# A change to a kernel

A Trainium2 kernel in raw Bass. Each change is traced through the code before it is run; then its result is given, and at the end why.

## The inputs

From the reference program:

~~~python
D_MODEL = 1024
BATCH = 1
SEQ = 256
DEPTH = 2
N_META = 16
BLOCK = 128
PAD = BLOCK - N_META
ROPE_THETA = 10000.0
NORM_EPS = 1e-6
MASK_VALUE = -1e30
MLA_HEADS = 8
MLA_Q_LORA = 256
MLA_KV_LORA = 128
MLA_NOPE = 64
MLA_ROPE = 32
MLA_V = 64
MLA_QK = MLA_NOPE + MLA_ROPE
SB_HEADS = 8
SB_HEAD_DIM = 64
DIFF_HEADS = 4
DIFF_HEAD_DIM = 64
DIFF_V_DIM = 2 * DIFF_HEAD_DIM
N_BRANCHES = 3
MLA_OUT = MLA_HEADS * MLA_V
SB_OUT = SB_HEADS * SB_HEAD_DIM
DIFF_QK = DIFF_HEADS * 2 * DIFF_HEAD_DIM
DIFF_OUT = DIFF_HEADS * DIFF_V_DIM
BRANCH_WIDTH = MLA_OUT + SB_OUT + DIFF_OUT
D_FF = 4 * D_MODEL
IN_SIZES = (MLA_Q_LORA, MLA_KV_LORA, MLA_ROPE,
            SB_OUT, SB_OUT, SB_OUT,
            DIFF_QK, DIFF_QK, DIFF_OUT,
            N_BRANCHES * D_MODEL)
IN_COLS = sum(IN_SIZES)
GRID_W = 64
CTX_LEN = 256
N_MIXERS = 4
MIX_RET, MIX_NAT, MIX_POOL, MIX_SWA = 0, 1, 2, 3
N_RET = len(range(MIX_RET, DEPTH, N_MIXERS))
N_NAT = len(range(MIX_NAT, DEPTH, N_MIXERS))
def setup_inputs(seed=0):
    out = dict(first_inputs(seed))
    for name, value in second_inputs(seed + 1).items():
        if name != "x":
            out[name + "_2"] = value
    return out
def setup_inputs(seed=0):
    import zlib
    import numpy as np
    out = dict(_drawn_inputs(seed))
    spreads = {}
    factors = {'ln1_g': 2.728,
     'mla_cq_norm_g': 8.0,
     'mla_ckv_norm_g': 8.0,
     'mla_q_norm_g': 8.0,
     'mla_k_norm_g': 8.0,
     'diff_q_norm_g': 5.307,
     'diff_k_norm_g': 5.942,
     'diff_lambda': 3.595,
     'diff_out_norm_g': 5.27,
     'gate_b': 8.0,
     'b_mod_2': 8.0,
     'norm_g_2': 8.0,
     'ret_gn_g_2': 8.0,
     'nat_rpb_2': 64.0,
     'final_norm_g_2': 8.575}
    for name, (base, spread) in spreads.items():
        noise = np.random.default_rng([zlib.crc32(name.encode()), seed]).standard_normal(out[name].shape)
        drawn = base * np.exp(spread * noise) if base else spread * noise
        out[name] = jnp.asarray(drawn.astype(out[name].dtype))
    for name, factor in factors.items():
        out[name] = (out[name] * factor).astype(out[name].dtype)
    return out
~~~

## The kernel

This version passes the check below. Parts that the changes do not touch are left out, as marked.

~~~python
from contextlib import ExitStack, contextmanager
import math
import numpy as np
import concourse.bass as bass
from concourse import mybir
F32 = mybir.dt.float32
F32R = mybir.dt.float32r
ACT = mybir.ActivationFunctionType
ALU = mybir.AluOpType
AX = mybir.AxisListType.X
P = 128
D = 1024
NC = D // P
NX, NM, NCTX = 256, 16, 256
T1 = NX + NM
T2 = NX + NCTX
# ... lines 17 to 28 left out
RAW, AHEAD, BANKS = 4, 3, 4
# ... lines 30 to 61 left out
    at = (0,) + cuts + (n,)
# ... lines 63 to 68 left out
class Count:
    def __init__(self):
        self.static, self.reg, self.per, self.entry = 0, None, 0, 0
    def add(self, n=1):
        self.static += n
# ... lines 74 to 76 left out
    def slot(self, n, ahead=0):
        assert self.reg is None or self.per % n == 0
        return (self.static + ahead) % n
    def round(self, n):
        s = self.static // n
        return s if self.reg is None or not self.per else self.reg * (self.per // n) + s
class Lane:
# ... lines 84 to 87 left out
    def count(self, sem):
        return self.seen.setdefault(sem.name, Count())
    def take(self, sem, n=1, lag=0):
        c = self.count(sem)
        c.add(n)
        if c.reg is not None or c.static > lag:
            self.eng.wait_ge(sem, c.value(lag))
    def settle(self, sem):
        c = self.count(sem)
        if c.reg is not None or c.static:
            self.eng.wait_ge(sem, c.value())
# ... lines 99 to 111 left out
def build_program(nc, t):
    ctx = ExitStack()
    with ctx:
# ... lines 115 to 131 left out
        sq = sb("sq", 2 * T2)
        tmp = sb("tmp", 2 * T2)
# ... lines 134 to 144 left out
        def ar(name, at, floats, dt=F32):
# ... lines 146 to 192 left out
        bank_free = [sem(f"bank_evacuated{i}") for i in range(BANKS)]
# ... lines 194 to 202 left out
        part_d, part_hi, part_lo = (sem(n) for n in ("hidden_ready", "hidden_hi_ready", "hidden_lo_ready"))
# ... lines 204 to 220 left out
        n_panels = t["panels"].shape[0]
        def width1(layer):
            return NX if layer == DEPTH - 1 else T1
        def wait_tiles(lane):
            for b in range(BANKS):
                k = (lane.tile.static - b + BANKS - 1) // BANKS
                if k > 0:
                    lane.eng.wait_ge(bank_free[b], k)
# ... lines 229 to 231 left out
        def _(sp):
# ... lines 233 to 235 left out
            for s in range(2):
                sp.dma_start(raw[:, s * PW:(s + 1) * PW], t["panels"][s, :, :]).then_inc(landed[s], 16)
            sp.dma_start(con[:, C_ROW:C_N], t["con"][:, C_ROW:C_N]).then_inc(tables_in, 16)
            for s in range(2, RAW):
                sp.dma_start(raw[:, s * PW:(s + 1) * PW], t["panels"][s, :, :]).then_inc(landed[s], 16)
            trips = n_panels // RAW - 1
            with sp.Fori(0, trips) as i:
                for s in range(RAW):
                    sp.wait_ge(panel_done, i * RAW + (s + 1))
                    sp.dma_start(raw[:, s * PW:(s + 1) * PW],
                                 t["panels"][bass.ds(i * RAW + (RAW + s), 1), :, :].rearrange("a p n -> p (a n)")).then_inc(landed[s], 16)
            for s in range(n_panels % RAW):
                sp.wait_ge(panel_done, trips * RAW + s + 1)
                sp.dma_start(raw[:, s * PW:(s + 1) * PW], t["panels"][(trips + 1) * RAW + s, :, :]).then_inc(landed[s], 16)
# ... lines 250 to 254 left out
        def _(pool):
# ... lines 256 to 259 left out
            def mod_group(g, last=False):
# ... lines 261 to 268 left out
                for q in range(4):
# ... lines 270 to 275 left out
                    for k in range(2):
                        if q or k:
                            step(mprod[:, :], w[k], c[0][k], ALU.mult)
                            step(acc[0], acc[0], mprod[:, :], ALU.add)
                        else:
                            step(acc[0], w[0], c[0][0], ALU.mult)
                    for k in range(2):
                        step(w[k], w[k], c[1][k], ALU.mult)
# ... lines 284 to 316 left out
        def _(pe):
# ... lines 318 to 323 left out
            def panel():
                s = lane.panel.slot(RAW)
# ... lines 326 to 329 left out
            def new_bank():
                b, r = lane.tile.slot(BANKS), lane.tile.round(BANKS)
                if not isinstance(r, int) or r > 0:
                    pe.wait_ge(bank_free[b], r)
# ... lines 334 to 353 left out
            def tiles(n, x_hi, x_lo, T, w, first=False, mod_at=(), mod_first=False):
                if mod_first:
                    mod_group()
                for i, (_, count) in enumerate(parts(n, mod_at)):
                    if i:
                        mod_group()
                    tiles_run(count, x_hi, x_lo, T, w, first and i == 0)
            def tiles_run(n, x_hi, x_lo, T, w, first):
                if first:
# ... lines 363 to 395 left out
            def stats_first(T):
                lane.take(acc_ready, NC - 2)
                for i, c0 in enumerate(NORM_TILES[T]):
                    pe.matmul(bank(6, i, i + 1), tmp[:, c0:c0 + P], ones[:, 0:1], start=(i == 0), stop=False)
            def stats_last(T):
                lane.take(sq_ready, NC)
                for i, c0 in enumerate(NORM_TILES[T]):
                    last = pe.matmul(bank(6, i, i + 1), sq[:, T2 + c0:T2 + c0 + P], ones[:, 0:1], start=False, stop=(i == len(NORM_TILES[T]) - 1))
                last.then_inc(stat_done, 1)
                for i, c0 in enumerate(NORM_TILES[T]):
                    lane.take(diag_ready)
                    last = pe.matmul(bank(5, c0, c0 + P), ones, sq[:, i * P:(i + 1) * P], start=True, stop=True)
# ... lines 408 to 430 left out
            def low_rank_sums():
                lane.take(low_sq)
                for c in range(3):
                    z = C_ROW + 31 - c // 2
                    last = pe.matmul(bank(4, 0, T1, 0, 2), con[:, z:z + 2], sq[:, c * T1:(c + 1) * T1], start=(c == 0), stop=(c == 2))
# ... lines 436 to 458 left out
            def units():
                us = ([(qm, i, MQK, i) for i in range(MH)] + [(km, i, MQK, MH + i) for i in range(MH)]
                      + [(dfq, i, P, 16 + 2 * i) for i in range(4)] + [(dfk, i, P, 24 + 2 * i) for i in range(4)])
                for u, (tens, i, rows, r) in enumerate(us):
# ... lines 463 to 465 left out
                    pe.matmul(bank(6, 0, T1, 0, UR), con[0:rows, z + 31 - r:z + 31 - r + UR], sq[0:rows, (u % 3) * T1:(u % 3 + 1) * T1], start=(u == 0), stop=(u == len(us) - 1))
                    lane.take(u_x)
                    lane.take(u_rot, lag=2)
# ... lines 469 to 471 left out
                lane.settle(u_rot)
# ... lines 473 to 506 left out
            for layer in range(DEPTH):
                tiles(12, xhi, xlo, T1, T1, first=True, mod_first=layer > 0)
# ... lines 509 to 538 left out
                def stick_scores(hh):
                    a, p0, w0 = hh % 2, 64 * (hh % 2), hh // 2 * T1
                    if hh >= 2:
                        pe.wait_ge(arg_ready, lane.count(arg_ready).static - 1)
# ... lines 543 to 553 left out
                for hh in range(SH):
# ... lines 555 to 563 left out
                    lane.count(arg_ready).add()
# ... lines 565 to 579 left out
                lane.count(sc_used).add(MH)
# ... lines 581 to 617 left out
                residual_tiles(NC, mhi, mlo, T, T1, ready=part_lo)
                tiles(FF1, xhi, xlo, T, T1, first=True, mod_at=MOD_TILES, mod_first=True)
                residual_tiles(FF1, fhi, flo, T, T1, norm=T1 if layer < DEPTH - 1 else T2, mod_after=MOD_FF, ready=part_lo)
            def swiglu_pe(T, norm=None, mod=False, mod_after=()):
                tiles(2 * FF2, xhi, xlo, T, T2, first=True, mod_at=MOD_TILES2 if mod else (), mod_first=mod)
                residual_tiles(FF2, ghi, glo, T, T2, norm=norm, mod_after=mod_after, ready=part_lo)
            def block2():
                swiglu_pe(T2, mod=True, mod_after=MOD_FF2)
                tiles(16, xhi, xlo, T2, T2, first=True, mod_first=True)
# ... lines 627 to 638 left out
                for r in range(RH):
# ... lines 640 to 656 left out
                    for c in range(4):
# ... lines 658 to 660 left out
                        last = pe.matmul(bank(7), ones, sq[:, (c % 2) * T2:(c % 2) * T2 + T2], start=(c == 0), stop=(c == 3))
# ... lines 662 to 664 left out
                residual_tiles(16, rhi, rlo, T2, T2, mod_after=MOD_RET, ready=part_lo)
                swiglu_pe(T2, mod=True, mod_after=MOD_FF3)
                swiglu_pe(T2)
                tiles(8, xhi, xlo, NX, T2, first=True)
# ... lines 669 to 705 left out
        def _(act):
            lane = Lane(act)
            def split():
                if lane.split.reg is None and lane.split.static >= n_panels:
                    return
                s = lane.split.slot(RAW)
                act.wait_ge(landed[s], (lane.split.round(RAW) + 1) * 16)
# ... lines 713 to 720 left out
            def panels(n, body=None, extra=(), tiles_each=1, first=0):
                trips, rest = divmod(n, 4)
                if trips:
                    with lane.loop(trips, [(lane.panel, 4), (lane.split, 4), (lane.tile, 4 * tiles_each)] + [(lane.count(s), 4 * k) for s, k in extra]) as i:
                        for j in range(4):
                            next_panel()
                            if body:
                                body(i * 4 + (first + j))
                            lane.tile.add(tiles_each)
                for j in range(rest):
                    next_panel()
                    if body:
                        body(first + trips * 4 + j)
                    lane.tile.add(tiles_each)
            def col(tens, i, w, n):
                return tens[:, i * w:i * w + n] if isinstance(i, int) else tens[:, bass.ds(i * w, n)]
            def evacuated():
                act.wait_ge(bank_free[lane.tile.slot(BANKS)], lane.tile.round(BANKS) + 1)
            def squares(m, T):
                if m >= 3:
                    lane.take(acc_ready)
                act.activation(sq[:, (m % 2) * T2:(m % 2) * T2 + T] if m else tmp[:, 0:T], h[:, m * T2:m * T2 + T], ACT.Square).then_inc(sq_ready, 1)
            def root(T):
                lane.count(acc_ready).add()
# ... lines 745 to 747 left out
            def norm(T, shifts=None, mod=False, then=None):
# ... lines 749 to 753 left out
                for c in range(NC):
                    lane.take(nx_ready)
                    if shifts is None:
                        act.activation(xhi[:, c * w:c * w + T], tmp[:, (c % 2) * T2:(c % 2) * T2 + T], ACT.Copy).then_inc(nhi_ready, 1)
                    else:
                        segs = shifts(c)
                        for c0, n, sh in segs:
                            last = act.activation(xhi[:, c * w + c0:c * w + c0 + n], tmp[:, (c % 2) * T2 + c0:(c % 2) * T2 + c0 + n], ACT.Identity, bias=sh)
# ... lines 762 to 786 left out
            for layer in range(DEPTH):
# ... lines 788 to 790 left out
                panels(12)
                wait_tiles(lane)
                act.activation(sq[:, 0:3 * T1], cqkv[:, :], ACT.Square).then_inc(low_sq, 1)
                panels(4, tiles_each=0)
# ... lines 795 to 797 left out
                panels(8)
                panels(4, tiles_each=0)
                lane.tile.add(len(QT) + 1)
                wait_tiles(lane)
                for i in range(2 * MH + 3):
                    lane.take(up_done)
                    b = lane.tile.slot(BANKS)
                    if i % 2 == 0:
                        if i < MH:
                            act.activation(qm[0:MQK, i * T1:(i + 1) * T1], bank(b, 0, T1, 0, MQK), ACT.Copy).then_inc(bank_free[b], 1)
                        elif i < 2 * MH:
                            j = i - MH
                            act.activation(km[0:MNOPE, j * T1:(j + 1) * T1], bank(b, 0, T1, 0, MNOPE), ACT.Copy).then_inc(bank_free[b], 1)
                        else:
                            j = i - 2 * MH
                            n = QT[j][1]
                            act.activation(vm[0:n, j * 512:(j + 1) * 512], bank(b, 0, 512, 0, n), ACT.Copy).then_inc(bank_free[b], 1)
# ... lines 815 to 820 left out
                for u in range(-1, len(src)):
                    if u + 1 < len(src):
# ... lines 823 to 826 left out
                        act.activation(sq[0:rows, a * T1:(a + 1) * T1], tens[0:rows, i * T1:(i + 1) * T1], ACT.Square).then_inc(u_sq, 1)
# ... lines 828 to 842 left out
                def latent_hi(hh):
                    p0, c = 64 * (hh % 2), hh // 2
                    b = lane.tile.slot(BANKS)
# ... lines 846 to 859 left out
                def softplus(hh):
# ... lines 861 to 864 left out
                    for v, w_ in zip(zs, ls):
                        act.activation(w_, v, ACT.Abs).then_inc(astep, 1)
                    lane.take(astep, 2)
                    for w_ in ls:
                        act.activation(w_, w_, ACT.Exp, scale=-1.0).then_inc(astep, 1)
                    lane.take(astep, 2)
                    for w_ in ls:
                        last = act.activation(w_, w_, ACT.Ln, bias=1.0)
                    last.then_inc(ln_ready, 1)
                def gate(i):
                    next_panel()
                    b = lane.tile.slot(BANKS)
                    g = layer * PL + P_GB
                    tens, at = gate_at(i)
                    act.activation(tens[:, at:at + T], bank(b, 0, T), ACT.Identity, bias=par[:, g + i:g + i + 1]).then_inc(bank_free[b], 1)
                    lane.tile.add()
                softplus(0)
                for hh in range(SH):
                    z = (hh % 2) * 1312
                    lane.take(arg_ready)
                    act.activation(att[:, z:z + 384], att[:, z:z + 384], ACT.Exp)
                    act.activation(att[0:16, z + 384:z + 656], att[0:16, z + 384:z + 656], ACT.Exp).then_inc(stick_ready, 1)
                    if hh + 1 < SH:
                        softplus(hh + 1)
                    lane.take(o_ready)
                    p0, c, b = 64 * (hh % 2), 4 + hh // 2, lane.tile.slot(BANKS)
                    act.activation(ohi[p0:p0 + 64, c * T1:(c + 1) * T1], bank(b, 0, T1, p0, p0 + 64), ACT.Copy).then_inc(ohi_ready, 1)
                    lane.tile.add()
                    for i in range(SG):
                        gate(hh * SG + i)
                    lane.tile.add(hh in MOD_STICK)
                lane.take(lam_ps)
                act.activation(sm[:, 42:44], bank(7, 0, 2), ACT.Exp).then_inc(lam_e, 1)
                def diff_exps(hh):
                    for a in range(2):
                        exps((hh % 2) * 864 + a * 432, (hh % 2) * 2 + a)
                diff_exps(0)
                for hh in range(DH):
                    if hh + 1 < DH:
                        diff_exps(hh + 1)
                    lane.take(pt_ready)
                    act.activation(att[:, 1728:1728 + 384], bank(6, 0, 384), ACT.Copy).then_inc(ptc_ready, 1)
                    act.activation(att[0:16, 1728 + 384:1728 + 656], bank(7, 0, 272, 0, 16), ACT.Copy).then_inc(ptm_ready, 1)
                    lane.take(o_ready)
                    b = lane.tile.slot(BANKS)
                    act.activation(dsq[:, hh * T1:(hh + 1) * T1], bank(b, 0, T1), ACT.Square).then_inc(do_sq, 1)
                    act.activation(dout[:, hh * T1:(hh + 1) * T1], bank(b, 0, T1), ACT.Copy).then_inc(bank_free[b], 1)
                    lane.tile.add(1 + (hh in MOD_DIFF))
                lane.take(do_ps)
                act.activation(rs[0:DH, 0:T1], bank(4, 0, T1, 0, DH), ACT.Sqrt, bias=eps[0:DH, 0:1], scale=1.0 / P).then_inc(do_rs, 1)
                act.preload_act_table(ACT.Sigmoid)
                for hh in range(DH):
                    lane.take(do_out)
                    c = 8 + hh
                    act.activation(ohi[:, c * T1:(c + 1) * T1], dout[:, hh * T1:(hh + 1) * T1], ACT.Copy).then_inc(ohi_ready, 1)
                wait_tiles(lane)
                for mp in range(NC // 2):
                    v = gates[:, :].rearrange("p (b c n) -> p b c n", b=2, c=NC)[:, :, 2 * mp:2 * mp + 2, 0:T]
                    for br in range(2):
                        act.activation(v[:, br], v[:, br], ACT.Sigmoid)
                    for m in (2 * mp, 2 * mp + 1):
                        tens, at = gate_at(2 * NC + m)
                        last = act.activation(tens[:, at:at + T], tens[:, at:at + T], ACT.Sigmoid)
                    last.then_inc(gate_ready, 1)
                for mp in range(NC // 2):
                    for br in range(3):
                        next_panel()
                        lane.tile.add(2)
                    for j in range(2):
# ... lines 934 to 939 stand in the diff
                    b = lane.tile.slot(BANKS)
                    v = tmp[:, (b % 2) * T2:(b % 2) * T2 + T]
                    act.activation(v, bank(b, 0, T), ACT.Relu).then_inc(bank_free[b], 1)
                def hidden_hi(i):
# ... lines 944 to 956 stand in the diff
                residual(FF1, T, T1 if layer < DEPTH - 1 else T2, MOD_FF)
                if layer + 1 < DEPTH:
                    load_up(layer + 1)
            def shifts(layer, j, T):
                def of(c):
                    at = layer * 2 * MODT + ((j * 3) * NC + c) * 2
                    return [(s * NX, NX, modv[:, at + s:at + s + 1]) for s in range(T // NX)]
                return of
            def swiglu(layer, j, T, norm_=None, mod=False, mod_after=()):
                norm(T, shifts(layer, j, T), mod, then=ACT.Silu)
                def pair(i):
                    next_panel()
                    b = lane.tile.slot(BANKS)
                    act.activation(tmp[:, (b // 2) * T2:(b // 2) * T2 + T], bank(b, 0, T), ACT.Silu).then_inc(bank_free[b], 1)
                    lane.tile.add()
                    next_panel()
                    evacuated()
                    lane.tile.add()
                    act.activation(col(ghi, i, T2, T), sq[:, (b // 2) * T2:(b // 2) * T2 + T], ACT.Copy).then_inc(part_hi, 1)
                for part, (at, n) in enumerate(parts(2 * FF2, MOD_TILES2 if mod else ())):
                    lane.tile.add(part > 0)
                    with lane.loop(n // 4, [(lane.panel, 4), (lane.split, 4), (lane.tile, 4)]) as i:
                        pair(i * 2 + at // 2)
                        pair(i * 2 + (at // 2 + 1))
                residual(FF2, T, norm_, mod_after)
            def block2():
                lane.take(mod2_ready)
                swiglu(0, 0, T2, None, True, MOD_FF2)
                act.dma_start(rtab[:, :], t["rtab"]).then_inc(rtab_in, 16)
                norm(T2, shifts(0, 1, T2), mod=True)
                act.activation(sm[:, 0:8], par[:, P_DEC:P_DEC + 2 * RH], ACT.Abs).then_inc(astep, 1)
                lane.take(astep)
                act.activation(sm[:, 8:16], sm[:, 0:8], ACT.Exp, scale=-1.0).then_inc(dk_e, 1)
                def qk_copy(i0):
                    def body(i):
                        b = lane.tile.slot(BANKS)
                        hd, c = divmod(i, 2)
                        act.activation(qk2[:, (hd * 4 + i0 + c) * T2:(hd * 4 + i0 + c + 1) * T2], bank(b), ACT.Copy, scale=1.0 if i0 == 0 else RQK ** -0.5).then_inc(bank_free[b], 1)
                    return body
                for i0 in (0, 2):
                    for i in range(8):
                        next_panel()
                        qk_copy(i0)(i)
                        lane.tile.add()
                for g in range(4):
                    for _ in range(3):
                        next_panel()
                    def evacuate():
                        for tt in range(4):
                            b = lane.tile.slot(BANKS)
                            if tt % 2 == 0:
                                act.activation(v2[:, tt * 2048 + g * 512:tt * 2048 + (g + 1) * 512], bank(b), ACT.Copy).then_inc(bank_free[b], 1)
                            lane.tile.add()
                    next_panel(evacuate)
                act.wait_ge(rtab_in, 16)
                def decay(r):
# ... lines 1013 to 1015 left out
                    act.activation(tmp[:, 0:512], rtab[:, R_G:R_G + 512], ACT.Exp, scale=sm[:, 36 + r:37 + r]).then_inc(r_e, 1)
                decay(0)
                for r in range(RH):
                    if r + 1 < RH:
                        decay(r + 1)
                    for c in range(4):
                        b = lane.tile.slot(BANKS)
                        lane.take(r_o)
                        act.activation(qk2[:, (r * 4 + c) * T2:(r * 4 + c + 1) * T2], bank(b), ACT.Copy).then_inc(bank_free[b], 1)
                        lane.tile.add()
                    for c in range(4):
                        lane.take(r_cen)
                        lane.take(r_var, lag=2)
                        act.activation(sq[:, (c % 2) * T2:(c % 2) * T2 + T2], qk2[:, (r * 4 + c) * T2:(r * 4 + c + 1) * T2], ACT.Square).then_inc(r_sq, 1)
# ... lines 1030 to 1034 left out
                def silu_gate(i):
                    b = lane.tile.slot(BANKS)
                    act.activation(tmp[:, (b % 2) * T2:(b % 2) * T2 + T2], bank(b), ACT.Silu).then_inc(bank_free[b], 1)
                    lane.take(part_d)
                    act.activation(col(rhi, i, T2, T2), sq[:, (b % 2) * T2:(b % 2) * T2 + T2], ACT.Copy).then_inc(part_hi, 1)
                act.preload_act_table(ACT.Silu)
                for i, (at, n) in enumerate(parts(16, MOD_TILES_G)):
                    lane.tile.add(i > 0)
                    panels(n, silu_gate, extra=((part_d, 1),), first=at)
# ... lines 1044 to 1049 left out
                def q_copy(i):
                    b = lane.tile.slot(BANKS)
                    act.activation(col(qn, i, NX, NX), bank(b, 0, NX), ACT.Copy, scale=64 ** -0.5).then_inc(bank_free[b], 1)
                panels(8, q_copy)
                def k_copy(i):
                    b = lane.tile.slot(BANKS)
                    act.activation(col(kn, i, T2, T2), bank(b), ACT.Copy).then_inc(bank_free[b], 1)
                panels(8, k_copy)
                for g in range(2):
                    for _ in range(3):
                        next_panel()
                    def evacuate():
                        for tt in range(4):
                            b = lane.tile.slot(BANKS)
                            if tt % 2 == 0:
                                act.activation(vn[:, tt * D + g * 512:tt * D + (g + 1) * 512], bank(b), ACT.Copy).then_inc(bank_free[b], 1)
# ... lines 1066 to 1101 left out
        def _(dve):
# ... lines 1103 to 1106 left out
            def split():
                if lane.split.reg is None and lane.split.static >= n_panels:
                    return
                s = lane.split.slot(RAW)
# ... lines 1111 to 1119 left out
            def panels(n, body=None, extra=(), tiles_each=1, first=0, before=None):
                def one(i):
                    next_panel(before and (lambda: before(i)))
                    if body:
                        body(i)
                    lane.tile.add(tiles_each)
                trips, rest = divmod(n, 4)
                if trips:
                    with lane.loop(trips, [(lane.panel, 4), (lane.split, 4), (lane.tile, 4 * tiles_each)] + [(lane.count(s), 4 * k) for s, k in extra]) as i:
                        for j in range(4):
                            one(i * 4 + (first + j))
                for j in range(rest):
                    one(first + trips * 4 + j)
            def col(tens, i, w, n):
                return tens[:, i * w:i * w + n] if isinstance(i, int) else tens[:, bass.ds(i * w, n)]
            def own(b):
                dve.wait_ge(bank_free[b], lane.tile.round(BANKS) + 1)
            def inverse_roots(T):
# ... lines 1138 to 1141 left out
                for i in range(n):
                    dve.tensor_scalar(sq[:, i * P:(i + 1) * P], con[:, C_ID:C_ID + P], sm[:, 52 + i:53 + i], None, ALU.mult).then_inc(diag_ready, 1)
                lane.take(rs_spread)
            def norm(T, gains, w, shifts=None, mod=False):
                mod_tile = mod and take_mod_tile()
                inverse_roots(T)
                def low(c):
                    lane.take(nhi_ready)
                    v = tmp[:, (c % 2) * T2:(c % 2) * T2 + T]
# ... lines 1151 to 1157 left out
                for c in range(NC):
                    if c >= 2:
                        lane.take(nlo_ready)
                    for c0, n, g in gains(c):
                        last = dve.scalar_tensor_tensor(tmp[:, (c % 2) * T2 + c0:(c % 2) * T2 + c0 + n], h[:, c * T2 + c0:c * T2 + c0 + n], g, bank(5, c0, c0 + n), ALU.mult, ALU.mult)
# ... lines 1163 to 1169 left out
            def accumulate(m, T):
                lane.take(sq_ready, 2 if m == 1 else 1)
                if m > 1:
                    lane.settle(acc_ready)
                dve.tensor_tensor(tmp[:, 0:T], tmp[:, 0:T], sq[:, (m % 2) * T2:(m % 2) * T2 + T], ALU.add).then_inc(acc_ready, 1)
                lane.count(acc_ready).add()
            def take_mod_tile():
                tile = lane.count(mod_done).static, lane.tile.slot(BANKS)
                lane.count(mod_done).add()
                lane.tile.add()
                return tile
            def mod_evacuate(g, b):
                dve.wait_ge(mod_done, g + 1)
                bm = par[:, P_BMOD + 4 * g:P_BMOD + 4 * g + 4].unsqueeze(2).broadcast_to([P, 4, 2])
                dve.tensor_tensor(modv[:, 8 * g:8 * g + 8].rearrange("p (m s) -> p m s", s=2),
                                  bank(b, 0, 8).rearrange("p (m s) -> p m s", s=2), bm, ALU.add).then_inc(bank_free[b], 1)
            def mod_tiles():
                mod_evacuate(*take_mod_tile())
            def residual(K, T, update, norm_=None, mod_after=()):
                norm_ = T if norm_ is None else norm_
                for m, (ends, inside) in enumerate(residual_tiles_of(K)):
# ... lines 1191 to 1200 left out
                    b = lane.tile.slot(BANKS)
# ... lines 1202 to 1206 left out
                if norm_:
                    lane.count(sq_ready).add()
            def add1(m, b, T):
                dve.tensor_tensor(h[:, m * T2:m * T2 + T], h[:, m * T2:m * T2 + T], bank(b, 0, T), ALU.add).then_inc(bank_free[b], 1)
# ... lines 1211 to 1223 left out
            def copy(dst, b, scale=None, p0=0, p1=P, n=T1):
                if scale is None:
                    dve.tensor_copy(dst, bank(b, 0, n, p0, p1)).then_inc(bank_free[b], 1)
                else:
                    dve.tensor_scalar(dst, bank(b, 0, n, p0, p1), scale, None, ALU.mult).then_inc(bank_free[b], 1)
# ... lines 1229 to 1233 left out
            lane.count(sq_ready).add()
# ... lines 1235 to 1238 left out
            for layer in range(DEPTH):
# ... lines 1240 to 1242 left out
                for i in range(12):
                    next_panel()
                    b = lane.tile.slot(BANKS)
# ... lines 1246 to 1254 left out
                for v, after in ((vs, True), (vd, False)):
                    for _ in range(4):
                        next_panel()
                    for i, (c0, n) in enumerate(QT):
                        copy(v[0:n, i * 512:(i + 1) * 512], lane.tile.slot(BANKS), None, 0, n, 512)
                        lane.tile.add()
                    if after:
                        lane.take(low_rs)
                        dve.reciprocal(rs[0:2, 0:T1], rs[0:2, 0:T1]).then_inc(low_inv, 1)
                        for i in range(8):
                            next_panel()
                            dst = dfq if i < 4 else dfk
                            copy(dst[:, (i % 4) * T1:(i % 4 + 1) * T1], lane.tile.slot(BANKS))
                            lane.tile.add()
                        lane.take(low_b)
                        for c in range(3):
                            g = L + (P_CQ + c if c < 2 else P_CKV)
                            v_ = cqkv[:, c * T1:(c + 1) * T1]
                            last = dve.scalar_tensor_tensor(v_, v_, par[:, g:g + 1], bank(6 + c // 2, 0, T1), ALU.mult, ALU.mult)
# ... lines 1274 to 1277 left out
                for i in range(2 * MH + 3):
                    lane.take(up_done)
                    b = lane.tile.slot(BANKS)
# ... lines 1281 to 1293 left out
                for u, (tens, i, rows) in enumerate(src):
# ... lines 1295 to 1297 left out
                    rot = tmp[0:rows, a * T2:a * T2 + T1]
                    lane.take(u_ps)
                    dve.tensor_tensor(rot, bank(4 + a, 0, T1, 0, rows), con[0:rows, ss:ss + T1], ALU.mult).then_inc(u_rot, 1)
                    dve.tensor_tensor(x, x, con[0:rows, cc:cc + T1], ALU.mult).then_inc(dstep, 1)
# ... lines 1302 to 1308 left out
                for u, (tens, i, rows) in enumerate(src):
                    x = tens[0:rows, i * T1:(i + 1) * T1]
                    lane.take(u_b)
                    dve.tensor_tensor(x, x, bank(4 + u % 2, 0, T1, 0, rows), ALU.mult).then_inc(u_out, 1)
                step(dve.memset(sm[:, 12:24], 1.0))
                def latent_lo(hh):
                    p0, c = 64 * (hh % 2), hh // 2
                    b = lane.tile.slot(BANKS)
                    lane.take(ohi_ready)
                    dve.tensor_tensor(olo[p0:p0 + 64, c * T1:(c + 1) * T1], bank(b, 0, T1, p0, p0 + 64), ohi[p0:p0 + 64, c * T1:(c + 1) * T1].bitcast(F32), ALU.subtract).then_inc(bank_free[b], 1)
# ... lines 1319 to 1321 left out
                def latent_probs(hh):
                    a = hh % 3
                    softmax_scales(a)
                    for i, (c0, n, rows) in enumerate(TILES3):
                        v = att[0:rows, a * 432 + c0:a * 432 + c0 + n]
                        last = dve.tensor_scalar(v, v, sm[0:rows, 24 + 3 * a + i:25 + 3 * a + i], None, ALU.mult)
# ... lines 1328 to 1343 left out
                def stick_in(hh):
# ... lines 1345 to 1349 left out
                    for c0, n, rows in ((0, 384, P), (384, 272, 16)):
                        w_ = att[0:rows, z + 656 + c0:z + 656 + c0 + n]
                        last = dve.scalar_tensor_tensor(w_, att[0:rows, z + c0:z + c0 + n], 0.0, w_, ALU.max, ALU.add)
                    last.then_inc(soft_ready, 1)
                stick_in(0)
                for hh in range(SH):
# ... lines 1356 to 1362 left out
                    p0, c, b = 64 * a, 4 + hh // 2, lane.tile.slot(BANKS)
                    dve.tensor_tensor(olo[p0:p0 + 64, c * T1:(c + 1) * T1], bank(b, 0, T1, p0, p0 + 64), ohi[p0:p0 + 64, c * T1:(c + 1) * T1].bitcast(F32), ALU.subtract).then_inc(bank_free[b], 1)
# ... lines 1365 to 1373 left out
                dve.tensor_tensor(sm[0:64, 40:42], lam2[:, :, 0:1].rearrange("p a b -> p (a b)"), lam2[:, :, 1:2].rearrange("p a b -> p (a b)"), ALU.mult).then_inc(lam_prod, 1)
# ... lines 1375 to 1380 left out
                for hh in range(DH):
                    if hh + 1 < DH:
                        if hh:
                            dve.wait_ge(pt_ready, lane.count(pt_ready).static + hh)
# ... lines 1385 to 1387 left out
                    step(dve.tensor_scalar(sm[:, 27 + 3 * a:30 + 3 * a], sm[:, 27 + 3 * a:30 + 3 * a], sm[:, 44:45], None, ALU.mult))
                    for i, (c0, n, rows) in enumerate(TILES3):
                        v = att[0:rows, at + 432 + c0:at + 432 + c0 + n]
                        last = dve.tensor_scalar(v, v, sm[0:rows, 27 + 3 * a + i:28 + 3 * a + i], None, ALU.mult)
                    step(last)
                    for i, (c0, n, rows) in enumerate(TILES3):
                        v, w_ = att[0:rows, at + c0:at + c0 + n], att[0:rows, at + 432 + c0:at + 432 + c0 + n]
                        last = dve.scalar_tensor_tensor(v, v, sm[0:rows, 24 + 3 * a + i:25 + 3 * a + i], w_, ALU.mult, ALU.subtract)
                    last.then_inc(p_ready, 1)
                    lane.tile.add()
                    if hh in MOD_DIFF:
                        mod_tiles()
                lane.count(pt_ready).add(DH)
                step(dve.tensor_scalar(sm[:, 45:46], par[:, L + P_DO:L + P_DO + 1], 1.0 - lam_init, None, ALU.mult))
                wait_tiles(lane)
                lane.take(do_rs)
                dve.reciprocal(rs[0:DH, 0:T1], rs[0:DH, 0:T1]).then_inc(do_inv, 1)
                for hh in range(DH):
                    v = dout[:, hh * T1:(hh + 1) * T1]
                    lane.take(do_b)
                    dve.scalar_tensor_tensor(v, v, sm[:, 45:46], bank(4 + hh, 0, T1), ALU.mult, ALU.mult).then_inc(do_out, 1)
                for hh in range(DH):
                    c = 8 + hh
                    v = dout[:, hh * T1:(hh + 1) * T1]
                    lane.take(ohi_ready)
                    dve.tensor_tensor(olo[:, c * T1:(c + 1) * T1], v, ohi[:, c * T1:(c + 1) * T1].bitcast(F32), ALU.subtract).then_inc(olo_ready, 1)
                T = width1(layer)
                wait_tiles(lane)
                def merged_lo(mp):
                    for j in range(2):
                        m, at = 2 * mp + j, (mp % 2 * 2 + j) * T1
                        lane.take(part_hi)
                        dve.tensor_tensor(mlo[:, m * T1:m * T1 + T], mrg[:, at:at + T], mhi[:, m * T1:m * T1 + T].bitcast(F32), ALU.subtract).then_inc(part_lo, 1)
                    lane.count(part_lo).add(2)
                for mp in range(NC // 2):
                    lane.take(gate_ready)
                    for br in range(3):
                        def products():
                            for j in range(2):
                                tens, at = gate_at(br * NC + 2 * mp + j)
                                b, gate = lane.tile.slot(BANKS, j), tens[:, at:at + T]
                                dst = gate if br else mrg[:, (mp % 2 * 2 + j) * T1:(mp % 2 * 2 + j) * T1 + T]
                                dve.tensor_tensor(dst, gate, bank(b, 0, T), ALU.mult).then_inc(bank_free[b], 1)
                        if br == 0:
                            lane.settle(part_lo)
                        next_panel(products)
                        lane.tile.add(2)
                        wait_tiles(lane)
                        if br:
                            for j in range(2):
                                tens, at = gate_at(br * NC + 2 * mp + j)
                                dst = mrg[:, (mp % 2 * 2 + j) * T1:(mp % 2 * 2 + j) * T1 + T]
                                ins = dve.tensor_tensor(dst, dst, tens[:, at:at + T], ALU.add)
                                if br == 1:
                                    step(ins)
                                else:
                                    ins.then_inc(part_d, 1)
                        elif mp:
                            merged_lo(mp - 1)
                merged_lo(NC // 2 - 1)
# ... lines 1448 to 1473 stand in the diff
                wait_tiles(lane)
            def mod_at(layer, j, kind):
                return layer * 2 * MODT + (j * 3 + kind) * NC * 2
            def gains2(layer, j, T):
                at = (layer * 3 + j) * NC * 2
                return lambda c: [(s * NX, NX, gsc[:, at + 2 * c + s:at + 2 * c + s + 1]) for s in range(T // NX)]
            def shifts(layer, j, T):
                at = mod_at(layer, j, 0)
                return lambda c: [(s * NX, NX, modv[:, at + 2 * c + s:at + 2 * c + s + 1]) for s in range(T // NX)]
            def add2(layer, j):
                at = mod_at(layer, j, 2)
                def update(m, b, T):
                    for s in range(T // NX):
                        x = h[:, m * T2 + s * NX:m * T2 + (s + 1) * NX]
                        last = dve.scalar_tensor_tensor(x, bank(b, s * NX, (s + 1) * NX), modv[:, at + 2 * m + s:at + 2 * m + s + 1], x, ALU.mult, ALU.add)
                    last.then_inc(bank_free[b], 1)
                return update
            def swiglu(layer, j, T, norm_=None, mod=False, mod_after=()):
                norm(T, gains2(layer, j, T), T2, shifts(layer, j, T), mod)
                def pair(i):
                    next_panel()
                    a = lane.tile.slot(BANKS)
                    v, w_ = tmp[:, (a // 2) * T2:(a // 2) * T2 + T], sq[:, (a // 2) * T2:(a // 2) * T2 + T]
                    own(a)
                    lane.tile.add()
                    b = lane.tile.slot(BANKS)
                    def gated():
                        lane.settle(part_lo)
                        dve.tensor_tensor(w_, v, bank(b, 0, T), ALU.mult).then_inc(bank_free[b], 1)
                    next_panel(gated)
                    own(b)
                    lane.tile.add()
                    lane.take(part_hi)
                    dve.tensor_tensor(col(glo, i, T2, T), w_, col(ghi, i, T2, T).bitcast(F32), ALU.subtract).then_inc(part_lo, 1)
                    lane.count(part_lo).add()
                for part, (at, n) in enumerate(parts(2 * FF2, MOD_TILES2 if mod else ())):
                    if part:
                        mod_tiles()
                    with lane.loop(n // 4, [(lane.panel, 4), (lane.split, 4), (lane.tile, 4), (lane.count(part_hi), 2), (lane.count(part_lo), 2)]) as i:
                        pair(i * 2 + at // 2)
                        pair(i * 2 + (at // 2 + 1))
                lane.settle(part_lo)
                residual(FF2, T, add2(layer, j), norm_, mod_after)
                wait_tiles(lane)
            def block2():
                def modulations(layer):
                    for j in range(3):
                        at = (layer * 3 + j) * NC
                        sc, ga = mod_at(layer, j, 1), mod_at(layer, j, 2)
                        g3 = par[:, P_NG + at:P_NG + at + NC].unsqueeze(2).broadcast_to([P, NC, 2])
                        dst = gsc[:, 2 * at:2 * at + 2 * NC].rearrange("p (c s) -> p c s", s=2)
                        last = dve.scalar_tensor_tensor(dst, modv[:, sc:sc + 2 * NC].rearrange("p (c s) -> p c s", s=2), 1.0, g3, ALU.add, ALU.mult)
                        if j != 1:
                            last = dve.tensor_scalar(modv[:, ga:ga + 2 * NC], modv[:, ga:ga + 2 * NC], 0.5, None, ALU.mult)
                    last.then_inc(mod2_ready, 1)
                    lane.take(mod2_ready)
# ... lines 1530 to 1537 left out
                step(dve.tensor_tensor(sm[:, 8:16], sm[:, 8:16], sm[:, 16:24], ALU.mult))
                step(dve.tensor_tensor(sm[:, 16:24], sm[:, 8:16], sm[:, 8:16], ALU.mult))
                step(dve.memset(sm[:, 24:32], 1.0 / 17))
                for k in (15, 13, 11, 9, 7, 5, 3, 1):
                    step(dve.tensor_tensor(sm[:, 24:32], sm[:, 24:32], sm[:, 16:24], ALU.mult))
                    step(dve.tensor_scalar(sm[:, 24:32], sm[:, 24:32], 1.0 / k, None, ALU.add))
                step(dve.tensor_tensor(sm[:, 24:32], sm[:, 24:32], sm[:, 8:16], ALU.mult))
                step(dve.tensor_scalar(sm[:, 32:40], dc, 0.0, None, ALU.min))
                step(dve.scalar_tensor_tensor(sm[:, 32:40], sm[:, 24:32], -2.0, sm[:, 32:40], ALU.mult, ALU.add))
# ... lines 1547 to 1550 left out
                for g in range(4):
                    for _ in range(3):
                        next_panel()
                    def evacuate():
                        for tt in range(4):
                            b = lane.tile.slot(BANKS)
# ... lines 1557 to 1566 left out
                    t1, t2_ = two(tmp[:, 0:512]), two(tmp[:, 512:1024])
                    dve.tensor_tensor(t1, x2, si, ALU.mult).then_inc(dstep, 1)
                    dve.tensor_tensor(t2_, x1, si, ALU.mult).then_inc(dstep, 1)
                    lane.take(dstep, 2)
                    dve.tensor_tensor(x1, x1, co, ALU.mult).then_inc(dstep, 1)
                    dve.tensor_tensor(x2, x2, co, ALU.mult).then_inc(dstep, 1)
# ... lines 1573 to 1576 left out
                def decay_args(r):
                    step(dve.tensor_scalar(dec[:, 0:512], rtab[:, R_B:R_B + 512], sm[:, 36 + r:37 + r], None, ALU.mult))
                    dve.scalar_tensor_tensor(dec[:, 0:512], rtab[:, R_A:R_A + 512], sm[:, 32 + r:33 + r], dec[:, 0:512], ALU.mult, ALU.add).then_inc(r_arg, 1)
                decay_args(0)
                def decayed(r):
                    lane.take(r_e)
                    step(dve.tensor_tensor(dec[:, 512:1024], dec[:, 512:1024], tmp[:, 0:512], ALU.add))
                    lane.take(r_s)
                    for i in range(3):
                        last = dve.tensor_tensor(prb[:, i * 512:(i + 1) * 512], bank(4 + i), dec[:, (i % 2) * 512:(i % 2) * 512 + 512], ALU.mult)
# ... lines 1587 to 1591 left out
                for r in range(RH):
# ... lines 1593 to 1595 left out
                    for c in range(4):
                        dve.scalar_tensor_tensor(o_(c), bank(7), -1.0 / RV, o_(c), ALU.mult, ALU.add).then_inc(r_cen, 1)
# ... lines 1598 to 1602 left out
                    for c in range(4):
                        g = P_GN + r * 4 + c
                        last = dve.scalar_tensor_tensor(o_(c), o_(c), par[:, g:g + 1], rs[:, :], ALU.mult, ALU.mult)
                    last.then_inc(r_gn, 1)
                lane.take(r_gn, RH)
                def gated(i):
                    b = lane.tile.slot(BANKS)
                    v, w_ = tmp[:, (b % 2) * T2:(b % 2) * T2 + T2], sq[:, (b % 2) * T2:(b % 2) * T2 + T2]
                    dve.wait_ge(bank_free[b], lane.tile.round(BANKS) + 1)
                    lane.settle(part_lo)
                    dve.tensor_tensor(w_, v, col(qk2, i, T2, T2), ALU.mult).then_inc(part_d, 1)
                    lane.take(part_hi)
                    dve.tensor_tensor(col(rlo, i, T2, T2), w_, col(rhi, i, T2, T2).bitcast(F32), ALU.subtract).then_inc(part_lo, 1)
                    lane.count(part_lo).add()
                for i, (at, n) in enumerate(parts(16, MOD_TILES_G)):
                    if i:
                        mod_tiles()
                    panels(n, gated, extra=((part_hi, 1), (part_lo, 1)), first=at)
                lane.settle(part_lo)
# ... lines 1622 to 1627 left out
                panels(16)
                for g in range(2):
                    for _ in range(3):
                        next_panel()
                    def evacuate():
                        for tt in range(4):
                            b = lane.tile.slot(BANKS)
# ... lines 1635 to 1655 left out
                for u in range(2 * NH):
# ... lines 1657 to 1660 left out
                    dve.tensor_scalar(v, v, sm[:, 6 + a:7 + a], None, ALU.mult).then_inc(n_p, 1)
# ... lines 1662 to 1672 left out
                for m in range(NC):
                    x = h[:, m * T2:m * T2 + NX]
                    dve.scalar_tensor_tensor(x, x, par[:, P_FG + m:P_FG + m + 1], bank(5, 0, NX), ALU.mult, ALU.mult).then_inc(fin_ready, 1)
# ... lines 1676 to 1794 left out
def layouts(a):
# ... lines 1796 to 1799 left out
    return {
        "panels": all_panels(a),
# ... lines 1802 to 1819 left out
~~~

## The check

Each version is built for the chip and then run in the instruction-level simulator with its race detector on. The run must end, and the outputs must be finite and agree with the reference within bounds. A version can fail by a data race, a semaphore race, a deadlock, NaN or inf, wrong values, a read of memory that it has not written, or a refusal by the build. The simulator fills memory that was never written with NaN and refuses most reads of bytes that still belong to an earlier tile. The race detector takes semaphore waits and drains, with what follows from them, as order. Queue order serves between TensorE's matmuls and transposes, except in the row-tile case below; on another engine it does not order a compute instruction's write after an earlier compute instruction's read, whatever the distance. It also counts as data races, when nothing orders them, two engines on one PSUM bank and 32-partition quadrant, reads included; two matmuls from different row tiles of one tiling mode into one bank and quadrant; and two Pool instructions in which different Q7 cores both read or both write the same 16 partitions, the cores being counted from each operand's start partition. A wait on an engine's compute instruction covers its earlier compute instructions. Most reads of SBUF or PSUM bytes last written under another tensor's name are refused, padding included.

## Change 1, to the kernel above

~~~diff
--- before.py
+++ after.py
@@ -934,6 +934,7 @@
                         m = 2 * mp + j
                         lane.take(part_d)
                         act.activation(mhi[:, m * T1:m * T1 + T], mrg[:, (mp % 2 * 2 + j) * T1:(mp % 2 * 2 + j) * T1 + T], ACT.Copy).then_inc(part_hi, 1)
+                lane.count(part_lo).add(NC)
                 residual(NC, T)
                 norm(T, mod=True)
                 def relu(i):
@@ -944,13 +945,22 @@
                     b = lane.tile.slot(BANKS, -1)
                     lane.take(part_d)
                     act.activation(col(fhi, i, T1, T), sq[:, (b % 2) * T2:(b % 2) * T2 + T], ACT.Copy).then_inc(part_hi, 1)
-                def relu_and_hi(i):
+                def squared(i):
+                    b = lane.tile.slot(BANKS)
+                    act.wait_ge(bank_free[b], lane.tile.round(BANKS) + 1)
+                    lane.take(part_lo, lag=2)
+                    act.activation(sq[:, (b % 2) * T2:(b % 2) * T2 + T], tmp[:, (b % 2) * T2:(b % 2) * T2 + T], ACT.Square).then_inc(part_d, 1)
+                def first_hidden(i):
+                    relu(i)
+                    squared(i)
+                def next_hidden(i):
                     relu(i)
                     hidden_hi(i - 1)
+                    squared(i)
                 for i, (at, n) in enumerate(parts(FF1, MOD_TILES)):
                     lane.tile.add(i > 0)
-                    panels(1, relu, first=at)
-                    panels(n - 1, relu_and_hi, extra=((part_d, 1),), first=at + 1)
+                    panels(1, first_hidden, extra=((part_lo, 1),), first=at)
+                    panels(n - 1, next_hidden, extra=((part_d, 1), (part_lo, 1)), first=at + 1)
                     hidden_hi(at + n - 1)
                 if layer == DEPTH - 1:
                     act.wait_ge(ctx_in, 16)
@@ -1448,26 +1458,19 @@
                 residual(NC, T, add1)
                 wait_tiles(lane)
                 norm(T, lambda c: [(0, T, par[:, L + P_LN2 + c:L + P_LN2 + c + 1])], T1, mod=True)
-                def squared(i):
-                    b = lane.tile.slot(BANKS)
-                    v, w_ = tmp[:, (b % 2) * T2:(b % 2) * T2 + T], sq[:, (b % 2) * T2:(b % 2) * T2 + T]
-                    dve.wait_ge(bank_free[b], lane.tile.round(BANKS) + 1)
-                    lane.settle(part_lo)
-                    dve.tensor_tensor(w_, v, v, ALU.mult).then_inc(part_d, 1)
                 def hidden_lo(i):
                     b = lane.tile.slot(BANKS, -1)
                     w_ = sq[:, (b % 2) * T2:(b % 2) * T2 + T]
                     lane.take(part_hi)
                     dve.tensor_tensor(col(flo, i, T1, T), w_, col(fhi, i, T1, T).bitcast(F32), ALU.subtract).then_inc(part_lo, 1)
                     lane.count(part_lo).add()
-                def squared_and_lo(i):
-                    squared(i)
+                def earlier_lo(i):
                     hidden_lo(i - 1)
                 for i, (at, n) in enumerate(parts(FF1, MOD_TILES)):
                     if i:
                         mod_tiles()
-                    panels(1, squared, first=at)
-                    panels(n - 1, squared_and_lo, extra=((part_hi, 1), (part_lo, 1)), first=at + 1)
+                    panels(1, first=at)
+                    panels(n - 1, earlier_lo, extra=((part_hi, 1), (part_lo, 1)), first=at + 1)
                     hidden_lo(at + n - 1)
                 lane.settle(part_lo)
                 residual(FF1, T, add1, T1 if layer < DEPTH - 1 else T2, MOD_FF)
~~~

### Trace

1. Hunks in order.
 - ACT, after the merge loop: `lane.count(part_lo).add(NC)` adds 8 to ACT's own count of `part_lo`. No instruction is emitted.
 - ACT, hidden layer: a new `squared(i)` waits on `bank_free[b]` and on `part_lo` with `lag=2`, reads `tmp`, writes `sq` and increments `part_d`. `first_hidden` and `next_hidden` call it, and `extra` gains `(part_lo, 1)`.
 - DVE: its `squared` goes, with its `bank_free` wait, its `lane.settle(part_lo)` and its `part_d` increment. `hidden_lo` stays, now called by `earlier_lo`.

2. Is the count right? DVE's `merged_lo` increments `part_lo` twice for each of 4 values of mp, so 8 = NC per layer. The first `lane.take(part_lo, lag=2)` in layer 0 raises ACT's count to 9 and waits for 7. For tile i the wait is 7+i. `hidden_lo(k)` brings the semaphore to 9+k, so 7+i means that `hidden_lo(i-2)` has finished. With FF1 = D_FF/128 = 32, layer 0 ends at 40. Layer 1 adds 8, and its first wait is 47 of an actual 48. The count matches in both layers.

3. Does the dynamic loop keep it? `panels(n - 1, ...)` runs trips of 4 and names `(part_lo, 1)`, so 4 per trip, which equals the four takes in a trip. `part_d` is taken once per body by `hidden_hi(i - 1)` and is listed too. `panels(1, ...)` has `divmod(1, 4)` = (0, 1), so its `extra` is unused and the static take counts. The body of `Count.value` is left out; the arguments are consistent.

4. Deadlock? For tile 5, ACT does relu(5), then hidden_hi(4), then squared(5), which needs lo(3). DVE issues lo(3) in the body of tile 4, after its panel step. Lo(3) needs part_hi(3), made by ACT in the body of tile 4, before squared(4). Hidden_hi(4) needs part_d(4) from ACT's squared(4), an earlier instruction of the same queue. No cycle appears, and none appears at the start: squared(0) and squared(1) ask for 7 and 8, both met by the merge.

5. Is `tmp` safe on ACT? relu(i) writes the half that squared(i-2) read. Before relu(i), hidden_hi(i-2), in the body of i-1, waited on `part_d` from squared(i-2). The read therefore finished first. squared(i) reads relu(i)'s output, and its `bank_free` wait with `round + 1` is the completion of that relu. Both close. The operands are SBUF to SBUF on ScalarE with Square, a legal form already used in `squares`.

6. Is `sq` safe inside one part? Slots are `b % 2` and each tile advances `lane.tile` by one. If tile 0 has b = 1, tiles 0, 1, 2, 3 use halves 1, 0, 1, 0. squared(2) rewrites the half that hidden_hi(0) and hidden_lo(0) read. Its wait is 9, which is lo(0) complete, and lo(0) itself waited for hidden_hi(0). In a middle trip, squared(i) against lo(i-2) has the same form. Lag 2 suits two halves that alternate strictly.

7. Do they alternate strictly between parts? At each cut ACT runs `lane.tile.add(i > 0)` to skip the modulation tile, which PE makes by `mod_group()` in `tiles` and DVE evacuates by `mod_tiles()`. Take the cut at tile a, with tile a-1 in bank 0. The modulation tile takes bank 1 and tile a takes bank 2. Halves: a-1 uses 0 % 2 = 0, and a uses 2 % 2 = 0. Tile a-2 in bank 3 used half 1. So squared(a) overwrites the half of tile a-1, not of tile a-2.

8. What does squared(a) wait for? `part_lo` >= 7+a, which is lo(a-2). The reader of the overwritten half is DVE's `hidden_lo(a - 1)`, called as `hidden_lo(at + n - 1)` after the earlier part; it brings `part_lo` to 8+a. The wait is one short of it. The removed DVE line `lane.settle(part_lo)` had waited for every earlier lo, so the skipped bank did no harm there.

9. Does another path order lo(a-1) before squared(a)?
 - ACT's own earlier read is covered: hidden_hi(a-1) precedes relu(a), and the wait on relu's `bank_free` covers earlier ACT instructions. That says nothing of DVE.
 - relu(a) needs PE's tile a. PE's `new_bank` waits for bank 2's previous user, tile a-3, freed by ACT's relu. The modulation tile uses bank 1 and waits for a-2's successor in rotation, also freed by ACT or long past.
 - DVE evacuates the modulation tile after lo(a-1), but tile a lies in another bank and does not need that evacuation.
 - PE's panel for tile a needs DVE's split, and the split runs ahead (`AHEAD` is 3), so in DVE's panel step of about tile a-3, before lo(a-1). The inside of `next_panel` is left out, yet a split ahead cannot carry an order from a later instruction.
 No printed line orders the pair.

10. Does a cut exist? The value of `MOD_TILES` is left out. The code passes it as `mod_at` with `mod_first=True`, and loops over `parts(FF1, MOD_TILES)` with `if i: mod_tiles()` and `lane.tile.add(i > 0)`. `at = (0,) + cuts + (n,)` makes one part per cut plus one. These lines serve only if at least one cut exists, which is likely.

11. Remaining places. `part_d` passes from DVE increments (8 in the merge) to ACT ones; ACT has already waited for all 8, so the later waits are met only by its own squares. DVE's dropped `bank_free` wait protected a `tmp` read that DVE no longer makes. DVE's lo(i) reads `sq` written by ACT, ordered through part_hi: hidden_hi(i) had waited for part_d(i).

12. Weighing: values, counts and progress hold. The fault is at each cut: ACT's squared(a) writes the `sq` half that DVE's hidden_lo(a-1) reads, with a wait that covers only lo(a-2). Once the detector compares the accesses, this is a write after read on two engines with nothing between. Wrong values would be only a consequence. The forecast is a data race, with the omitted cut list as the remaining doubt.

Verdict before the run: it fails with a data race (chance of passing: 9 in 100).

### Result

The version failed with a data race.

~~~text
RaceCondition: Single-core race (core 0)
WRITE(sq_56) without proper synchronization with prior op READ(sq_56) which is DVE instruction #588, but this WRITE is only synchronized with DVE instructions through #587.
Prior Instruction I-20614 : DVE TensorTensor wait:S[hidden_hi_ready]>=24 out=[dt.float32r@flo_93_set+4080:[[8704, 128], [1, 272]]] in=[dt.float32@sq_56_set+512:[[1024, 128], [1, 272]], dt.float32@fhi_92_set+4080:[[8704, 128], [1, 272]]] op=AluOpType.subtract  update:S[hidden_lo_ready]++1
Current Instruction I-15857 : ACT Activation wait:S[hidden_lo_ready]>=23 out=[dt.float32@sq_56_set+512:[[1024, 128], [1, 272]]] in=[dt.float32@tmp_57_set+512:[[1024, 128], [1, 272]], 0, 1, 0] func=ActivationFunctionType.Square  update:S[hidden_ready]++1
~~~

## Trying a fix

Step 8 found it, with a = 16: DVE #588 writes `flo` at 4080 = 15 * 272, so it is hidden_lo(15); ACT's `hidden_lo_ready` >= 23 is 7 + 16, squared(16). Both touch `sq` at 512. The first square of a part needs 24, which is lag 1.

~~~diff
--- before.py
+++ after.py
@@ -946,12 +946,12 @@
                     lane.take(part_d)
                     act.activation(col(fhi, i, T1, T), sq[:, (b % 2) * T2:(b % 2) * T2 + T], ACT.Copy).then_inc(part_hi, 1)
-                def squared(i):
+                def squared(i, lag=2):
                     b = lane.tile.slot(BANKS)
                     act.wait_ge(bank_free[b], lane.tile.round(BANKS) + 1)
-                    lane.take(part_lo, lag=2)
+                    lane.take(part_lo, lag=lag)
                     act.activation(sq[:, (b % 2) * T2:(b % 2) * T2 + T], tmp[:, (b % 2) * T2:(b % 2) * T2 + T], ACT.Square).then_inc(part_d, 1)
                 def first_hidden(i):
                     relu(i)
-                    squared(i)
+                    squared(i, lag=1)
                 def next_hidden(i):
                     relu(i)
~~~

At a cut, squared(a) now waits for 8 + a, which includes hidden_lo(a-1). DVE issues that before `mod_tiles()`, and its hidden_hi(a-1) precedes squared(a) on ACT, so no cycle forms. Tile 0 waits for the merge's 8, already due. Inside a part halves alternate and lag 2 remains enough. No count changes. The remaining risk is a second race hidden by the first, in a left-out line; none shows in the printed ones. Chance of passing: 88 in 100.

The patched version passed the check.

The run confirms the order at the cuts; the patched version was not run on a chip. It cures the fault: ACT's first square after a cut waits for DVE's last lo, so the two are now ordered on the shared half, and that missing order was the race. "The first square of a part needs 24" is false in general: 24 belongs to tile 16 in layer 0; layer 0's tile 0 waits for 8. Every later part starts with `first_hidden`, and no other printed place needs the mend.

## Why change 1 failed

At a cut two successive tiles share a half of `sq`, so the square has to wait for the immediately preceding lo, not for the one before it. In the kernel before the change, `squared` ran on DVE behind `lane.settle(part_lo)`, which waited for every earlier lo.

The rule comes from the message; the Trainium skill's architecture page agrees that engines are independent and unsynced access to the same memory is a real hazard. A chip could get wrong `flo` values (not run).

The trace in hindsight. Steps 7 and 8 decided it: the skipped bank repeats the half, and the wait is one short.

Step 5 is false at a cut: "relu(i) writes the half that squared(i-2) read". There relu(16) writes the half of squared(15); step 9's order through hidden_hi(a-1) covers it.

Step 9 is false in "waits for a-2's successor in rotation": that is tile a-1, which is in bank 0 in the trace's example, while bank 1 was last used by tile a-4, also freed by ACT. The finding stands.

Step 10 guessed that a cut exists, `MOD_TILES` being left out; the result shows one at 16. Step 9's point on `next_panel` and step 3's on `Count.value` rested on left-out lines.

To carry over. When a full wait such as `lane.settle` becomes a wait with a fixed lag over two alternating halves, check each place where the slot counter skips a tile, since two successive users may then share one half.
